# A change to a kernel

A Trainium2 kernel in raw Bass. Each change is traced through the code before it is run; then its result is given, and at the end why.

## The inputs

From the reference program:

~~~python
D_MODEL = 1024
BATCH = 1
SEQ = 256
DEPTH = 1
N_META = 16
RMS_EPS = 1e-6
N_HEADS = 16
HEAD_DIM = 64
ATTN_WIDTH = N_HEADS * HEAD_DIM
ROT_DIM = HEAD_DIM // 4
ROPE_THETA = 500000.0
IDX_HEADS = 8
IDX_DIM = 64
IDX_ROT_DIM = IDX_DIM // 4
TOPK_KEYS_MAX = 256
Q_BLOCK = 128
SSM_INNER = 2 * D_MODEL
SSM_HEAD_DIM = 64
SSM_HEADS = SSM_INNER // SSM_HEAD_DIM
SSM_GROUPS = 4
SSM_STATE = 128
CONV_WIDTH = 4
CONV_CH = SSM_INNER + 2 * SSM_GROUPS * SSM_STATE
CHUNK = 128
N_EXPERTS = 32
TOP_K = 4
EXPERT_FF = D_MODEL
SWIGLU_LIMIT = 7.0
SWIGLU_ALPHA = 1.702
N_BRANCH = 2
IN_SPLITS = (ATTN_WIDTH, ATTN_WIDTH, ATTN_WIDTH, IDX_HEADS * IDX_DIM, IDX_DIM, IDX_HEADS, SSM_INNER, SSM_INNER, SSM_GROUPS * SSM_STATE, SSM_GROUPS * SSM_STATE, SSM_HEADS, N_BRANCH * D_MODEL)
IN_WIDTH = sum(IN_SPLITS)
kernel_name = "hybrid_dsa_ssd_moe_block"
_drawn_inputs = setup_inputs
def setup_inputs(seed: int = 0) -> dict:
    key = jax.random.key(seed)
    ks = jax.random.split(key, 21)
    def nrm(k, shape, scale):
        return jax.random.normal(k, shape, jnp.float32) * scale
    dt0 = jnp.exp(jax.random.uniform(ks[6], (DEPTH, SSM_HEADS), jnp.float32) * (math.log(0.1) - math.log(0.001)) + math.log(0.001))
    return {
        'x': nrm(ks[0], (BATCH, SEQ, D_MODEL), 1.0),
        'meta_tokens': nrm(ks[1], (N_META, D_MODEL), 1.0),
        'norm1_g': 1.0 + nrm(ks[2], (DEPTH, D_MODEL), 0.05),
        'w_in': nrm(ks[3], (DEPTH, D_MODEL, IN_WIDTH), D_MODEL ** -0.5),
        'conv_w': nrm(ks[4], (DEPTH, CONV_WIDTH, CONV_CH), CONV_WIDTH ** -0.5),
        'conv_b': nrm(ks[5], (DEPTH, CONV_CH), 0.02),
        'dt_bias': dt0 + jnp.log(-jnp.expm1(-dt0)),
        'a_log': jnp.log(jax.random.uniform(ks[7], (DEPTH, SSM_HEADS), jnp.float32, 1.0, 16.0)),
        'd_skip': 1.0 + nrm(ks[8], (DEPTH, SSM_HEADS), 0.1),
        'ssm_norm_g': 1.0 + nrm(ks[9], (DEPTH, SSM_INNER), 0.05),
        'w_o_attn': nrm(ks[10], (DEPTH, ATTN_WIDTH, D_MODEL), ATTN_WIDTH ** -0.5),
        'w_o_ssm': nrm(ks[11], (DEPTH, SSM_INNER, D_MODEL), SSM_INNER ** -0.5),
        'w_out': nrm(ks[12], (DEPTH, D_MODEL, D_MODEL), D_MODEL ** -0.5),
        'norm2_g': 1.0 + nrm(ks[13], (DEPTH, D_MODEL), 0.05),
        'w_router': nrm(ks[14], (DEPTH, D_MODEL, N_EXPERTS), D_MODEL ** -0.5),
        'b_router': nrm(ks[15], (DEPTH, N_EXPERTS), 0.01),
        'w_gate_up': nrm(ks[16], (DEPTH, N_EXPERTS, D_MODEL, 2 * EXPERT_FF), D_MODEL ** -0.5),
        'b_gate_up': nrm(ks[17], (DEPTH, N_EXPERTS, 2 * EXPERT_FF), 0.02),
        'w_down': nrm(ks[18], (DEPTH, N_EXPERTS, EXPERT_FF, D_MODEL), EXPERT_FF ** -0.5),
        'b_down': nrm(ks[19], (DEPTH, N_EXPERTS, D_MODEL), 0.02),
        'final_g': 1.0 + nrm(ks[20], (D_MODEL,), 0.05),
    }
def setup_inputs(seed=0):
    import zlib
    import numpy as np
    out = dict(_drawn_inputs(seed))
    spreads = {}
    factors = {'b_gate_up': 5.693, 'b_down': 6.619}
    for name, (base, spread) in spreads.items():
        noise = np.random.default_rng([zlib.crc32(name.encode()), seed]).standard_normal(out[name].shape)
        drawn = base * np.exp(spread * noise) if base else spread * noise
        out[name] = jnp.asarray(drawn.astype(out[name].dtype))
    for name, factor in factors.items():
        out[name] = (out[name] * factor).astype(out[name].dtype)
    return out
~~~

## The kernel

This version passes the check below. Parts that the changes do not touch are left out, as marked.

~~~python
import math
import numpy as np
import concourse.bass as bass
from concourse import mybir
F32 = mybir.dt.float32
BF16 = mybir.dt.bfloat16
I32 = mybir.dt.int32
U32 = mybir.dt.uint32
ALU = mybir.AluOpType
ACT = mybir.ActivationFunctionType
AX = mybir.AxisListType
P = 128
D = 1024
# ... lines 14 to 16 left out
RT = SEQ // P
KD = D // P
HEADS, HD = 16, 64
# ... lines 20 to 27 left out
GH = SSM_HEADS // GROUPS
CONV_W = 4
CONV_TILES = (SSM_INNER + 2 * GROUPS * P) // P
EXPERTS = 32
TOP_K = 4
# ... lines 33 to 36 left out
SLOTS = 64
OVERFLOW_MAX = SEQ * TOP_K // SLOTS
MASKED = -3.0e38
PICKED = -3.3e38
UNROUTED = 1000.0
# ... lines 42 to 47 left out
BLOCKS = (["S"] + [f"X{i}" for i in range(6)] + [f"Z{i}" for i in range(4)] + ["QI", "K0", "K1", "V0", "V1", "Q0", "Q1"]
          + ["G2", "G3"] + [f"OS{i}" for i in range(4)] + ["G0", "G1", "OA0", "OA1", "WO0", "WO1"])
GATE_ORDER = (2, 3, 0, 1)
PAIRS = HEADS // 2
# ... lines 52 to 59 left out
def constants():
    part = np.arange(P)[:, None]
    free = np.arange(P)[None, :]
    inv = np.exp(np.float32(-math.log(ROPE_THETA)) * np.arange(HALF, dtype=np.float32) / np.float32(HALF)).astype(np.float32)
    ang = np.arange(T_ALL, dtype=np.float32)[:, None] * inv[None, :]
    table = np.concatenate([np.cos(ang), np.sin(ang)], axis=1).astype(np.float32)
    rope = np.zeros((P, 3, ROT), np.float32)
    rope[:, 0] = table[N_META:N_META + P]
    rope[:, 1] = table[N_META + P:]
    rope[:N_META, 2] = table[:N_META]
    block = np.arange(1, 4)[:, None]
    parts = {
# ... lines 72 to 78 stand in the diff
        "row_expert": part % EXPERTS,
        "rope": rope.reshape(P, -1),
        "codes": np.tile((EXPERTS * block + np.arange(EXPERTS)[None, :]).reshape(1, -1), (P, 1)),
        "thresholds": np.tile((SLOTS * block + 0 * np.arange(EXPERTS)[None, :]).reshape(1, -1), (P, 1)),
        "turns": np.tile(np.arange(OVERFLOW_MAX), (P, 1)),
# ... lines 84 to 88 left out
    return np.concatenate([a.astype(np.float32) for a in parts.values()], axis=1), where
def build(nc, x, x_t, cols_in, heads_in, w_small, w_blocks, w_router, b_router, w_gate_up, b_gate_up, w_down, b_down, final_g, out):
# ... lines 91 to 98 left out
    ident, tri_le, tri_lt, ones = cst("ident"), cst("tri_le"), cst("tri_lt"), mem("ones", P)[:, :]
    slots = cst("slots").rearrange("p (b s) -> p b s", b=4)
# ... lines 101 to 103 left out
    hrow = mem("hrow", RT * D)[:, :].rearrange("p (t d) -> p t d", t=RT)
# ... lines 105 to 126 left out
    def split(ap, a):
        return ap.rearrange("p (a b) -> p a b", a=a)
# ... lines 129 to 186 left out
    hn2 = split(carve(RT * D), RT)
# ... lines 188 to 192 left out
    logit, dense_w, routed, posm = (split(carve(2 * EXPERTS), 2) for _ in range(4))
    v8, idxf, e4, w4 = (split(carve(16), 2) for _ in range(4))
    idx8 = split(mem("idx8", 16, U32)[:, :], 2)
    pick = split(carve(2 * 4 * EXPERTS), 2)
    dwT = split(carve(2 * P), 2)
    rstat = carve(16)
# ... lines 199 to 204 left out
    xe_flat = hnT.rearrange("p k t -> p (k t)")[:, 0:512]
# ... lines 206 to 213 left out
    act, actT, xrow = upc, sig, y_sb
# ... lines 215 to 231 left out
    PS = nc.alloc_psum_tensor("ps", [P, 8, 512], F32)
    def bank(i):
        return PS[:, i, :]
# ... lines 235 to 276 left out
    sq2, rstd2, hn2_ok, hn2T_ps = sem("sq2"), sem("rstd2"), sem("hn2_ok"), sem("hn2T_ps")
    logit_ps, negv_ok, e4_ok, dense_ok, route_ps, route_ok = (sem(n) for n in (
        "logit_ps", "negv_ok", "e4_ok", "dense_ok", "route_ps", "route_ok"))
    routed_ok = sem("routed_ok")
    dwT_ok = sem("dwT_ok")
# ... lines 282 to 286 left out
    h2T_dve, h2T_act, wr_ok, count_ok = sem("h2T_dve"), sem("h2T_act"), sem("wr_ok"), sem("count_ok")
    hot_ok, bias_ps, xrow_ps2, xrow_sb, selw_ok = (sem(n) for n in ("hot_ok", "bias_ps", "xrow_ps2", "xrow_sb", "selw_ok"))
    sel_ok, selT_ps, selT_ok, xe_ps, xe_ok, gu_ps, gmin_ok, upc_ok, upg_ok, sig_ok, act_ok = (sem(n) for n in (
# ... lines 290 to 303 left out
    with block:
        @block.sync
        def _(sp):
# ... lines 307 to 329 left out
            for n, name in enumerate(BLOCKS):
# ... lines 331 to 339 left out
                if name == "WO0":
                    sp.wait_ge(pv_ps, PAIRS)
# ... lines 342 to 350 left out
                if name == "Q0":
                    sp.wait_ge(arg_ok, 3 * GROUPS)
                    sp.dma_start(hrow, x[0].rearrange("(t p) d -> p t d", p=P)).then_inc(hrow_in, 16)
# ... lines 354 to 365 left out
            def load_expert(u, e, peeled=False):
# ... lines 367 to 370 left out
                for kind, parts, load, freed, counts in (("gu", GU_PARTS, load_gate_up, gu_free, KD), ("dn", DN_PARTS, load_down, dn_free, 4)):
                    per = KD // parts
                    for i in range(parts):
# ... lines 374 to 381 left out
                        for n, part in enumerate(halves):
                            sp.wait_ge(freed, (u - ago) * counts + counts * (part[-1] + 1) // KD)
# ... lines 384 to 403 left out
            sp.wait_ge(hn2_ok, RT)
# ... lines 405 to 429 left out
        def _(pool):
# ... lines 431 to 433 left out
            for i in range(3):
# ... lines 435 to 437 left out
                pool.tensor_tensor(bias_raw, bias_raw, bias_part16, ALU.subtract).then_inc(bias_part, 1)
# ... lines 439 to 441 left out
            def add_squares(g):
                pool.wait_ge(ysq_ok, g + 1)
                pool.tensor_tensor(y_square[:, 0:512], y_square[:, 0:512], y_square[:, 512:1024], ALU.add).then_inc(ysq_sum, 1)
                pool.wait_ge(ysq_sum, 2 * g + 1)
                pool.tensor_tensor(y_square[:, 0:256], y_square[:, 0:256], y_square[:, 256:512], ALU.add).then_inc(ysq_sum, 1)
# ... lines 447 to 459 left out
        def _(pe):
            def turn(dst, src):
                return pe.transpose(dst, src, ident[0:src.shape[0], 0:src.shape[0]])
# ... lines 463 to 474 left out
            for j in range(CONV_TILES):
# ... lines 476 to 489 left out
                if j == 0:
                    pe.wait_ge(sums_ok, 4)
                    pe.matmul(bank(0)[:, 0:T_ALL], ones, squares[0][:, 0:T_ALL], start=True, stop=True).then_inc(sums_ps, 1)
# ... lines 493 to 512 left out
            def group_sums(g):
                pe.wait_ge(ysq_sum, 2 * g + 2)
                pe.wait_ge(xrow_ok, 3 * min(g + 2, GROUPS))
                pe.matmul(bank(4)[:, 0:SEQ], ones, y_square[:, 0:SEQ], start=True, stop=True).then_inc(gsum_ps, 1)
# ... lines 517 to 677 left out
            def filler(n):
                if n < 2:
                    pe.wait_ge(turn_ok, 3 + KD)
                    gate(n)
                elif n < 4:
                    pe.wait_ge(gate_ok, n - 1)
                    gate(n)
                elif n < 12:
                    if n < 6:
                        pe.wait_ge(gate_ok, n - 1)
                    elif 8 <= n < 10:
                        pe.wait_ge(os_ok, n - 7)
                    ssm_out(n - 4)
                else:
                    if n < 14:
                        pe.wait_ge(os_ok, n - 9)
                    else:
                        pe.wait_ge(gate_ok, n - 9)
                    gate(n - 8)
# ... lines 697 to 706 left out
            def turn_probs(p):
# ... lines 708 to 711 left out
                for o in range(2):
                    pe.wait_ge(prob_ok, 2 * p + o + 1)
                    pr = prob[:, (2 * p + o) % 4]
                    turn(bank(2 + o)[0:32, 384:512], pr[:, 0:32])
                    turn(bank(4 + p % 2)[0:32, 256 + P * o:384 + P * o], pr[:, 144:176])
                    for i, c in enumerate((16, 160, 288)):
                        mm = turn(bank(2 + o)[:, at(i)], pr[:, c:c + P])
# ... lines 719 to 729 left out
                mm.then_inc(pv_ps, 1)
            filler(0)
            pe.wait_ge(rope_ok, 6)
# ... lines 733 to 747 stand in the diff
                if t:
                    pe.wait_ge(gate_ok, 7 + c)
                for k in range(KD):
# ... lines 751 to 753 left out
            def turn_u(t):
                pe.wait_ge(u_ok, 2 * t + 2)
                for k in range(KD):
                    mm = turn(bank(2 * t + k // 4)[:, at(k % 4)], gates[:, t, P * k:P * k + P])
                mm.then_inc(uT_ps, 1)
            pe.wait_ge(attnT_ok, PAIRS)
# ... lines 760 to 773 left out
            def turn_rows(t, cs):
                pe.wait_ge(h2_ok, 2 * t + cs[-1] + 1)
                for c in cs:
                    for i in range(4):
                        k = 4 * c + i
                        mm = turn(bank(4 + 2 * t + c)[:, P * i:P * i + P], hrow[:, t, P * k:P * k + P])
# ... lines 780 to 790 left out
            def open_sum(t, c):
                return pe.matmul(bank(2 * t + c), ident, hrow[:, t, 512 * c:512 * c + 512], start=True, stop=False, skip_group_check=True)
# ... lines 793 to 805 left out
            open_sum(0, 0)
            router(1, 1)
            open_sum(0, 1)
# ... lines 809 to 821 stand in the diff
            def keep_warm(n, width=512):
                for i in range(n):
                    pe.matmul(bank(6)[:, 0:width], ident, cst("slots")[:, 0:width], start=True, stop=True)
            def down_bias(quarters):
                if quarters:
                    pe.wait_ge(bdn_in, 16)
                for n in quarters:
                    t, c = n // 2, n % 2
                    pe.matmul(bank(n), dwT[0:EXPERTS, t, :], bdn[0:EXPERTS, 512 * c:512 * c + 512],
                              start=False, stop=False, skip_group_check=True)
            quarters = [(b, a) for b in range(2) for a in range(2)]
            def gather(u):
                pe.wait_ge(hn2_ok, 2)
                pe.wait_ge(sel_ok, u + 1)
                for t in range(RT):
                    for c in range(2):
# ... lines 838 to 850 stand in the diff
                                   bias_parts[0:96, FF * b + 512 * a:FF * b + 512 * a + 512], start=True, stop=False)
                mm.then_inc(bias_ps, 1)
            def part_of(u, kind, i, peeled):
                if isinstance(u, int) and (u, kind, i) in held:
# ... lines 855 to 858 left out
                if isinstance(u, int) and u == FINE and part == (GU_PARTS if kind == "gu" else DN_PARTS) - 1 and 2 * (i % len(whole)) >= len(whole):
                    pe.wait_ge(late_half[kind], 16)
                    return None
                skipped = sum(whole <= set(parts) for e, parts in HELD.items() if not isinstance(u, int) or e < u) if peeled else 0
                more = 0 if isinstance(u, int) and u == 0 else 16 * 3 if kind == "dn" or part == 0 else 16
                pe.wait_ge((gu_in if kind == "gu" else dn_in)[part], (u - skipped) * 16 + 32 + more)
                return None
            def gate_up(u, peeled):
                for k in range(KD):
                    w = part_of(u, "gu", k, peeled)
                    w = w[0] if w else gu_chunk[k]
                    for b, a in quarters:
                        mm = pe.matmul(bank(4 + b)[64 * a:64 * a + 64, :], xe[:, 2 * (k % 4) + k // 4, :],
# ... lines 872 to 877 stand in the diff
                mm.then_inc(selT_ps, 1)
            def turn_act(u):
                pe.wait_ge(act_ok, u + 1)
                for j in range(4):
                    mm = turn(bank(4)[:, P * j:P * j + P], act[:, P * j:P * j + P])
                mm.then_inc(actT_ps, 1)
            def down(u, peeled):
                pe.wait_ge(actT_ok, u + 1)
                pe.wait_ge(selT_ok, u + 1)
                for kk in range(KD):
# ... lines 888 to 890 left out
                    for c in range(2):
                        mm = pe.matmul(bank(7)[64 * c:64 * c + 64, :], actT[:, P * j + SLOTS * a:P * j + SLOTS * a + SLOTS],
# ... lines 893 to 895 left out
            def scatter(done):
                pe.wait_ge(ysb_ok, done)
                for t in range(RT):
                    for c in range(2):
                        mm = pe.matmul(bank(2 * t + c), selT[64 * c:64 * c + 64, P * t:P * t + P], y_sb[64 * c:64 * c + 64, :],
                                       start=False, stop=False, skip_group_check=True)
                    mm.then_inc(scat_ps if t else scat_top_ps, 1)
            def prepare(u):
                gather(u)
                turn_tokens(u)
                start_bias(u)
            def unit(u, ahead, peeled=False, owed=True, biases=()):
# ... lines 908 to 914 left out
                else:
                    keep_warm(2)
                turn_act(u)
                if ahead:
                    turn_tokens(u + 1)
                else:
                    keep_warm(1, P)
                down(u, peeled)
# ... lines 923 to 936 stand in the diff
            unit(BIASED, True, biases=range(2))
            unit(BIASED + 1, True, biases=range(2, 4))
            with pe.Fori(BIASED + 2, LOOPED) as u:
# ... lines 940 to 950 left out
        def _(act_e):
            chain = [0]
            def link(ins):
                chain[0] += 1
                ins.then_inc(act_chain, 1)
                act_e.wait_ge(act_chain, chain[0])
            def act_f(o, i, f, **kw):
                return nc.scalar.activation(o, i, f, **kw)
            def copy(o, i):
                return nc.scalar.activation(o, i, ACT.Copy)
            act_e.wait_ge(zeroed, 3)
            act_f(stat[:, 9:10], stat[:, 8:9], ACT.Sqrt)
            for i in range(2):
                act_e.wait_ge(x_in[i], 16)
                act_f(squares[i], xT[:, 4 * i:4 * i + 4, :].rearrange("p k t -> p (k t)"), ACT.Square).then_inc(sq1, 1)
            act_e.wait_ge(sums_ps, 1)
            act_f(rstd_row, bank(0)[:, 0:T_ALL], ACT.Sqrt, scale=1.0 / D, bias=stat[:, 8:9]).then_inc(root1, 1)
# ... lines 968 to 971 left out
            link(act_f(dt_e, dt_n, ACT.Exp))
            act_e.wait_ge(vec_in, 16)
            act_f(ea_log, bc[:, 1, :], ACT.Exp)
            act_f(dt_l, dt_e, ACT.Ln, bias=ones[:, 0:1]).then_inc(dt_act, 1)
            for j in range(CONV_TILES):
                act_e.wait_ge(conv_ok, j + 1)
                act_f(xbcT[:, j, :], conv_acc[:, j % 3, :], ACT.Silu, bias=convb_col[j]).then_inc(xbc_ok, 1)
# ... lines 979 to 984 left out
                if j == 11:
                    act_e.wait_ge(acs_ps, 1)
                    copy(acs.rearrange("p a b -> p (a b)"), bank(0)[:, 0:128]).then_inc(dt_act, 1)
                    act_f(neg_acs.rearrange("p a b -> p (a b)"), bank(0)[:, 0:64], ACT.Copy, scale=-1.0)
# ... lines 989 to 991 left out
            def decay_exp(g, rows, first, last):
# ... lines 993 to 1008 left out
            def squared(g):
# ... lines 1010 to 1012 left out
                act_f(y_square, yT.rearrange("p j t -> p (j t)"), ACT.Square).then_inc(ysq_ok, 1)
            def rooted(g):
                act_e.wait_ge(gsum_ps, g + 1)
                act_e.wait_ge(*((ssmT_ok, 4 * g) if g else (sums_out, 16)))
                act_f(rstd_y, bank(4)[:, 0:SEQ], ACT.Sqrt, scale=1.0 / 512, bias=stat[:, 8:9]).then_inc(groot_ok, 1)
            for g in range(GROUPS):
# ... lines 1019 to 1031 left out
                for hf in range(2):
# ... lines 1033 to 1035 left out
                    act_f(gated[:, 512 * hf:512 * hf + 512], bank(6 + hf), ACT.Tanh, scale=0.5).then_inc(tanh_ok, 1)
# ... lines 1037 to 1046 left out
            def relu(n, banks, width):
# ... lines 1048 to 1050 left out
                act_f(split(relu_b[:, n % 2, 0:2 * width], 2), PS[:, banks:banks + 2, 0:width], ACT.Relu, scale=HD ** -0.5).then_inc(relu_ok, 1)
# ... lines 1052 to 1089 left out
            def gate_tanh(n):
                b, t = GATE_ORDER[n // 2], n % 2
                act_e.wait_ge(gate_ps, n + 1)
                act_f(gates[:, t, 512 * b:512 * b + 512], bank(6 + t), ACT.Tanh, scale=0.5).then_inc(gate_ok, 1)
            def filled(n):
                if n < 4:
                    gate_tanh(n)
                elif n >= 12:
                    gate_tanh(n - 8)
            def head_exp(h):
# ... lines 1100 to 1103 left out
                act_f(pr[:, 0:144], s[:, 0:144], ACT.Exp, scale=HD ** -0.5, bias=st[:, 2:3], accum_out=st[:, 4:5])
                act_f(pr[:, 144:416], s[:, 144:416], ACT.Exp, scale=HD ** -0.5, bias=st[:, 3:4], accum_out=st[:, 5:6]).then_inc(exp_s_ok, 1)
            def attn_copy(p):
                act_e.wait_ge(pv_ps, p + 1)
                copy(attnT[:, p, :], bank(4 + p % 2)[:, 0:SEQ]).then_inc(attnT_ok, 1)
            filled(0)
            queries_turned(2)
# ... lines 1111 to 1121 stand in the diff
                    act_e.wait_ge(pT_ps, 2 * p + o + 1)
                    if o:
# ... lines 1124 to 1130 stand in the diff
                copy(uT[:, 0:4, P * t:P * t + P], split(bank(2 * t), 4)).then_inc(uT_act, 1)
            def square(t, c):
                act_e.wait_ge(h2_ok, 2 * t + c + 1)
                act_f(junk[2 * t + c], hrow[:, t, 512 * c:512 * c + 512], ACT.Square, accum_out=rstat[:, 2 * t + c:2 * t + c + 1]).then_inc(sq2, 1)
# ... lines 1135 to 1137 left out
            act_f(stat[:, 10:11], stat[:, 8:9], ACT.Sqrt)
# ... lines 1139 to 1142 left out
            square(1, 1)
            rows_turned(1)
            act_e.wait_ge(rstd2, 1)
            act_f(rstat[:, 6:8], rstat[:, 6:8], ACT.Sqrt, scale=1.0 / D, bias=stat[:, 8:9]).then_inc(rstd2, 1)
# ... lines 1147 to 1157 stand in the diff
                copy(xrow, bank(6)).then_inc(xrow_sb, 1)
            def unit(u, ahead, last=False):
                act_e.wait_ge(selT_ps, u + 1)
                act_e.wait_ge(scat_ps, u + 1)
                copy(selT, bank(7)[:, 0:256]).then_inc(selT_ok, 1)
                act_e.wait_ge(gmin_ok, u + 1)
                act_f(sig, gmin, ACT.Sigmoid, scale=ALPHA).then_inc(sig_ok, 1)
                if ahead:
                    tokens_out(u + 1)
                act_e.wait_ge(actT_ps, u + 1)
                copy(actT, bank(4)).then_inc(actT_ok, 1)
                if not last:
# ... lines 1170 to 1176 stand in the diff
            for u in range(LOOPED, EXPERTS):
                unit(u, u < EXPERTS - 1, last=u == EXPERTS - 1)
            act_e.wait_ge(route_ok, 1)
            over = act_e.value_load(n_over[0:1, 0:1], min_val=0, max_val=OVERFLOW_MAX)
# ... lines 1181 to 1185 left out
            act_f(stat[:, 13:14], stat[:, 8:9], ACT.Sqrt)
            for t in range(RT):
                act_e.wait_ge(*((scat_ps, EXPERTS + 1) if t else (scat_top_ps, EXPERTS)))
                act_f(junk2[t], PS[:, 2 * t:2 * t + 2, :], ACT.Square, accum_out=rstat[:, t:t + 1]).then_inc(sq3, 1)
                act_e.wait_ge(sq3, t + 1)
                act_f(rstat[:, 2 + t:3 + t], rstat[:, t:t + 1], ACT.Sqrt, scale=1.0 / D, bias=stat[:, 8:9]).then_inc(root3, 1)
        @block.vector
        def _(dve):
            V = nc.vector
            chain = [0]
            def link(ins):
                chain[0] += 1
                ins.then_inc(dve_chain, 1)
                dve.wait_ge(dve_chain, chain[0])
            V.memset(small_t[:, 208:312], 0.0).then_inc(zeroed, 1)
            V.memset(stat[:, 8:9], EPS).then_inc(zeroed, 1)
            V.memset(ones, 1.0).then_inc(zeroed, 1)
# ... lines 1203 to 1208 left out
            for n in (4, 2, 1):
                other = squares[1][:, 0:4 * T_ALL] if n == 4 else squares[0][:, n * T_ALL:2 * n * T_ALL]
                V.tensor_tensor(squares[0][:, 0:n * T_ALL], squares[0][:, 0:n * T_ALL], other, ALU.add).then_inc(sums_ok, 2 if n == 1 else 1)
# ... lines 1212 to 1214 left out
            V.reciprocal(rstd_row, rstd_row).then_inc(rstd1, 1)
# ... lines 1216 to 1219 left out
            def conv(j):
# ... lines 1221 to 1224 left out
                if j < RAW:
                    link(V.tensor_tensor(unscaled[:, j, :], ps[:, 0:T_ALL], rstd_row, ALU.mult))
                    ps = unscaled[:, j, :]
                link(V.tensor_scalar(ca, ps[:, 0:T_ALL], conv_col[3][j], None, ALU.mult))
                for back in range(1, CONV_W):
                    i = V.scalar_tensor_tensor(out=ca[:, back:], in0=ps[:, 0:T_ALL - back], scalar=conv_col[3 - back][j],
                                               in1=ca[:, back:], op0=ALU.mult, op1=ALU.add)
                    if back < CONV_W - 1:
                        link(i)
                i.then_inc(conv_ok, 1)
            def decay_args(g, n):
                hs = slice(GH * g, GH * g + GH)
                rows, first, last, col = ((0, 0, 4, 0), (1, 0, GH, P), (0, 4, GH, 0))[n]
# ... lines 1238 to 1245 left out
            for j in range(CONV_TILES):
# ... lines 1247 to 1252 left out
                if j == RAW + 1:
                    dve.wait_ge(dt_act, 1)
                    V.scalar_tensor_tensor(out=dtv, in0=dt_x, scalar=0.0, in1=dt_l, op0=ALU.max, op1=ALU.add).then_inc(dt_dve, 1)
# ... lines 1256 to 1258 left out
                if j == 14:
                    dve.wait_ge(dt_act, 2)
                    V.tensor_tensor(to_end[0:32, :], acs[0:32, 3, :], acs[0:32, 2, :], ALU.subtract).then_inc(dt_dve, 1)
                if j in (21, 22, 23):
                    decay_args(0, j - 21)
            def decay_products(g):
                dve.wait_ge(cb_ps, g + 1)
                V.tensor_tensor(split(cb[:, 0:4 * P], 2)[:, :, 0:P], split(bank(3), 2)[:, :, 0:P],
                                tri_le.unsqueeze(1).broadcast_to([P, 2, P]), ALU.mult).then_inc(cb_masked, 1)
# ... lines 1268 to 1270 left out
                for n, (d, c, width) in enumerate(((decay0[:, 0:4, :], cb[:, 0:SEQ], SEQ), (decay1, cb[:, SEQ:SEQ + P], P),
                                                   (decay_meta, cb[:, 3 * P:3 * P + SEQ], SEQ), (decay0[:, 4:GH, :], cb[:, 0:SEQ], SEQ))):
                    dve.wait_ge(exp_ok, 4 * g + n + 1)
                    V.tensor_tensor(d, d, c.unsqueeze(1).broadcast_to([P, d.shape[1], width]), ALU.mult).then_inc(decay_ok, 1)
            def gate_z(g, hf):
                dve.wait_ge(tanh_ok, 2 * g + hf + 1)
                v = gated[:, 512 * hf:512 * hf + 512]
                V.scalar_tensor_tensor(out=v, in0=v, scalar=1.0, in1=bank(6 + hf), op0=ALU.add, op1=ALU.mult).then_inc(z_used, 1)
            def y_sum(g):
# ... lines 1280 to 1282 left out
                for j in range(4):
                    V.scalar_tensor_tensor(out=yT[:, j, :], in0=xbcT[:, 4 * g + j, N_META:T_ALL], scalar=skip_col[4 * g + j],
                                           in1=bank(j % 2)[:, SEQ * (j // 2):SEQ * (j // 2) + SEQ], op0=ALU.mult, op1=ALU.add).then_inc(y_read, 1)
# ... lines 1286 to 1307 left out
            def rope(v, tiles, n_heads, tab):
# ... lines 1309 to 1318 left out
                V.tensor_tensor(b, tmp[2], tmp[3], ALU.add).then_inc(rope_ok, 1)
# ... lines 1320 to 1328 left out
            def add_index_heads(n, t, heads_of):
                keys = P * (t + 1)
                dve.wait_ge(relu_ok, n + 1)
                for i in heads_of:
                    for o in range(2):
                        w = small[:, t, 64 + 2 * i + o:65 + 2 * i + o]
                        first = 512 * o + keys * (i - heads_of[0])
# ... lines 1336 to 1349 left out
            for t in range(RT):
# ... lines 1351 to 1353 left out
                link(V.tensor_tensor(work[:, t, keys - P:keys], score[:, t, keys - P:keys], cst("causal_neg"), ALU.add))
            for r in range(TOPK_KEYS // 8):
# ... lines 1356 to 1358 left out
                link(j)
# ... lines 1360 to 1362 left out
                link(j)
# ... lines 1364 to 1369 left out
            link(j)
            for t in range(RT):
                j = V.tensor_tensor(am[t][:, P * t:P * t + P], am[t][:, P * t:P * t + P], cst("causal"), ALU.mult)
            link(j)
            for t in range(RT):
                j = V.tensor_scalar(am[t], am[t], 1.0, 1.0e30, ALU.subtract, ALU.mult)
# ... lines 1376 to 1384 left out
            def head_scores(h):
# ... lines 1386 to 1389 left out
                link(V.tensor_tensor(s, bank(h % 2)[:, 0:416], amask, ALU.add))
                V.tensor_reduce(st[:, 0:1], s[:, 0:144], AX.X, ALU.max)
                link(V.tensor_reduce(st[:, 1:2], s[:, 144:416], AX.X, ALU.max))
                V.tensor_scalar(st[:, 2:4], st[:, 0:2], -(HD ** -0.5), None, ALU.mult).then_inc(s_ok, 1)
            def head_norm(h):
                dve.wait_ge(exp_s_ok, h + 1)
                st, pr = head_stat[:, h % 4], prob[:, h % 4]
                link(V.reciprocal(st[:, 6:8], st[:, 4:6]))
                V.tensor_scalar(pr[:, 0:144], pr[:, 0:144], st[:, 6:7], None, ALU.mult)
                V.tensor_scalar(pr[:, 144:416], pr[:, 144:416], st[:, 7:8], None, ALU.mult).then_inc(prob_ok, 1)
            def gated_ssm(t, c):
                dve.wait_ge(os_ps, 4 * c + t + 3)
                g = gates[:, t, D + 512 * c:D + 512 * c + 512]
                V.scalar_tensor_tensor(out=g, in0=g, scalar=1.0, in1=bank(6 + t), op0=ALU.add, op1=ALU.mult).then_inc(os_ok, 1)
            head_scores(0)
            head_scores(1)
            for p in range(PAIRS):
                head_norm(2 * p)
                head_norm(2 * p + 1)
# ... lines 1409 to 1417 stand in the diff
                for c in range(2):
                    g, s1 = (gates[:, t, at + 512 * c:at + 512 * c + 512] for at in (0, D))
                    dve.wait_ge(gate_ok, 8)
                    dve.wait_ge(oa_ps, 2 * t + c + 1)
                    link(V.scalar_tensor_tensor(out=g, in0=g, scalar=1.0, in1=bank(4 + 2 * t + c), op0=ALU.add, op1=ALU.mult))
                    dve.wait_ge(os_ok, 4)
                    V.tensor_tensor(g, g, s1, ALU.add).then_inc(u_ok, 1)
# ... lines 1425 to 1429 left out
            def residual(t, c):
                dve.wait_ge(hrow_in, 16)
                dve.wait_ge(wo_ps, 2 * t + c + 1)
                h = hrow[:, t, 512 * c:512 * c + 512]
                V.scalar_tensor_tensor(out=h, in0=bank(2 * t + c), scalar=0.5, in1=h, op0=ALU.mult, op1=ALU.add).then_inc(h2_ok, 1)
# ... lines 1435 to 1438 left out
            V.tensor_tensor(w_r, w_r, g2_cols.unsqueeze(2).broadcast_to([P, KD, EXPERTS]), ALU.mult).then_inc(wr_ok, 1)
# ... lines 1440 to 1446 left out
            V.tensor_tensor(rstat[:, 6:8], rstat[:, 0:4:2], rstat[:, 1:4:2], ALU.add).then_inc(rstd2, 1)
            dve.wait_ge(rstd2, 2)
            V.reciprocal(rstat[:, 6:8], rstat[:, 6:8]).then_inc(rstd2, 1)
            dve.wait_ge(rstd2, 3)
            dve.wait_ge(logit_ps, 2)
            for t in range(RT):
                j = V.scalar_tensor_tensor(out=logit[:, t, :], in0=bank(4 + 2 * t)[:, 0:EXPERTS], scalar=rstat[:, 6 + t:7 + t],
                                           in1=br_bc, op0=ALU.mult, op1=ALU.add)
            link(j)
# ... lines 1456 to 1462 stand in the diff
            link(V.tensor_copy(idxf, idx8))
            pick4 = pick.rearrange("p t (i e) -> p t i e", i=TOP_K)
# ... lines 1465 to 1480 stand in the diff
                for t in range(RT):
                    j = V.tensor_scalar(sel[:, t, :], slot_ids(b)[:, 0:SLOTS], posm[:, t, bass.ds(e, 1)], None, ALU.is_equal)
# ... lines 1483 to 1491 stand in the diff
                for t in range(RT):
                    j = V.tensor_scalar(selw[:, t, :], slot_ids(b), posm[:, t, bass.ds(e, 1)], dense_w[:, t, bass.ds(e, 1)],
                                        ALU.is_equal, ALU.mult)
# ... lines 1495 to 1503 left out
                V.scalar_tensor_tensor(out=upc, in0=upc, scalar=1.0, in1=gmin, op0=ALU.add, op1=ALU.mult).then_inc(upg_ok, 1)
                dve.wait_ge(upg_ok, u + 1)
                dve.wait_ge(sig_ok, u + 1)
                V.tensor_tensor(act, upc, sig, ALU.mult).then_inc(act_ok, 1)
# ... lines 1508 to 1522 stand in the diff
                unit(u, u, None, u < EXPERTS - 1)
            dve.wait_ge(dn_free, EXPERTS * 4)
            V.tensor_copy(y_sb, bank(7)).then_inc(ysb_ok, 1)
            over = dve.value_load(n_over[0:1, 0:1], min_val=0, max_val=OVERFLOW_MAX)
            with dve.If(over > 0):
                link(V.tensor_tensor_scan(seq[0:1, :], ones[0:1, 0:96], flags[0:1, :], 0.0, ALU.mult, ALU.add))
                link(V.tensor_tensor(seq[0:1, :], seq[0:1, :], flags[0:1, :], ALU.mult))
                link(V.tensor_scalar(seq[0:1, :], seq[0:1, :], 1.0, None, ALU.subtract))
                link(V.tensor_tensor(one_hot[0:1], seq[0:1, :].unsqueeze(1).broadcast_to([1, OVERFLOW_MAX, 96]),
                                     cst("turns")[0:1, :].unsqueeze(2).broadcast_to([1, OVERFLOW_MAX, 96]), ALU.is_equal))
                link(V.tensor_tensor(one_hot[0:1], one_hot[0:1], cst("codes")[0:1, :].unsqueeze(1).broadcast_to([1, OVERFLOW_MAX, 96]), ALU.mult))
                link(V.tensor_reduce(codes_f[0:1, :], one_hot[0:1], AX.X, ALU.add))
                V.tensor_copy(codes[0:1, :], codes_f[0:1, :]).then_inc(codes_ok, 1)
                dve.wait_ge(codes_ok, 1)
                with dve.Fori(0, over) as j:
# ... lines 1538 to 1540 left out
                    tokens_in(jj + EXPERTS)
# ... lines 1542 to 1544 left out
            for t in range(RT):
                dve.wait_ge(root3, t + 1)
                V.reciprocal(rstat[:, 4 + t:5 + t], rstat[:, 2 + t:3 + t]).then_inc(rstd3, 1)
                dve.wait_ge(rstd3, t + 1)
                V.scalar_tensor_tensor(out=split(final[:, t, :], 2), in0=PS[:, 2 * t:2 * t + 2, :], scalar=rstat[:, 4 + t:5 + t],
                                       in1=split(gf_bc, 2), op0=ALU.mult, op1=ALU.mult).then_inc(out_ok, 1)
_INS = ["x", "x_t", "cols_in", "heads_in", "w_small", "w_blocks", "w_router", "b_router", "w_gate_up", "b_gate_up", "w_down", "b_down", "final_g"]
def laid_out(inputs):
    w_in = np.asarray(inputs["w_in"])[0].reshape(KD, P, -1)
    o_ssm, o_attn, w_out = (np.asarray(inputs[n])[0] for n in ("w_o_ssm", "w_o_attn", "w_out"))
    def block(name):
        i = int(name[-1]) if name[-1].isdigit() else 0
        if name[:2] == "OS":
            return o_ssm[D * (i % 2):D * (i % 2) + D].reshape(KD, P, -1)[:, :, 512 * (i // 2):512 * (i // 2) + 512]
        if name[:2] in ("OA", "WO"):
            return (o_attn if name[:2] == "OA" else w_out).reshape(KD, P, -1)[:, :, 512 * i:512 * i + 512]
        base = {"X": C_X, "Z": C_Z, "K": C_K, "V": C_V, "Q": C_Q, "G": C_GATE}[name[0]]
        at = C_QI if name == "QI" else base + 512 * i
        return w_in[:, :, at:at + 512]
    def rows(a):
        return a.transpose(1, 0, 2).reshape(P, -1)
    gate_up = np.asarray(inputs["w_gate_up"])[0].reshape(EXPERTS, GU_PARTS, KD // GU_PARTS, P, 2 * FF)
    down = np.asarray(inputs["w_down"])[0].reshape(EXPERTS, DN_PARTS, KD // DN_PARTS, P, D)
    seq = np.concatenate([np.asarray(inputs["meta_tokens"]), np.asarray(inputs["x"])[0]], axis=0)
    columns = [np.asarray(inputs[n])[0].reshape(-1, P).T for n in ("conv_w", "conv_b", "norm1_g", "ssm_norm_g", "norm2_g")]
    columns.append(np.repeat(np.asarray(inputs["d_skip"])[0], HD).reshape(-1, P).T)
    heads = np.concatenate([np.asarray(inputs[n])[0] for n in ("dt_bias", "a_log")])
    blocks = [rows(block(name)) for name in BLOCKS[1:]]
    blocks[0] = blocks[0].reshape(P, KD, 4, P).transpose(0, 2, 1, 3).reshape(P, SLOT)
    return {
        **inputs,
        "x_t": seq.T.reshape(2, 4, P, T_ALL).transpose(0, 2, 1, 3).reshape(2, P, 4 * T_ALL),
        "cols_in": np.concatenate(columns, axis=1),
        "heads_in": np.broadcast_to(heads, (P, 64)),
        "w_small": rows(np.concatenate([w_in[:, :, C_KI:C_KI + 72], w_in[:, :, C_DT:C_DT + 32]], axis=2)),
# ... lines 1580 to 1598 left out
~~~

## The check

Each version is built for the chip and then run in the instruction-level simulator with its race detector on. The run must end, and the outputs must be finite and agree with the reference within bounds. A version can fail by a data race, a semaphore race, a deadlock, NaN or inf, wrong values, a read of memory that it has not written, or a refusal by the build. The simulator fills memory that was never written with NaN and refuses most reads of bytes that still belong to an earlier tile.

## Change 1, to the kernel above

~~~diff
--- before.py
+++ after.py
@@ -72,7 +72,7 @@
         "ident": (part == free),
         "tri_le": (part <= free),
         "tri_lt": (part < free),
-        "slots": np.tile((SLOTS * np.arange(4)[:, None] + free % SLOTS).reshape(1, -1), (P, 1)),
+        "slots": np.tile((UNROUTED + SLOTS * np.arange(4)[:, None] + free % SLOTS).reshape(1, -1), (P, 1)),
         "causal": (free <= part),
         "causal_neg": np.where(free <= part, 0.0, MASKED),
         "experts": np.tile(np.arange(EXPERTS), (P, 1)),
@@ -733,15 +733,16 @@
             turn_queries(4)
             turn_queries(6)
             scores(0)
+            filler(1)
             for p in range(PAIRS):
                 if p + 1 < PAIRS:
                     scores(p + 1)
-                filler(p + 1)
+                filler(p + 2)
                 if p:
                     values(p - 1)
                 turn_probs(p)
             values(PAIRS - 1)
-            for n in range(PAIRS + 1, 2 * PAIRS):
+            for n in range(PAIRS + 2, 2 * PAIRS):
                 filler(n)
             def attn_out(t, c):
                 loaded(pe, f"OA{c}")
@@ -809,13 +810,11 @@
             open_sum(1, 0)
             open_sum(1, 1).then_inc(scat_ps, 1)
             pe.wait_ge(routed_ok, 1)
-            pe.matmul(bank(6)[:, 0:32], tri_lt, routed[:, 0, :], start=True, stop=True)
-            pe.matmul(bank(6)[:, 32:64], ones, routed[:, 0, :], start=True, stop=False)
-            pe.matmul(bank(6)[:, 32:64], tri_lt, routed[:, 1, :], start=False, stop=True).then_inc(route_ps, 1)
-            def counts():
-                for t in range(RT):
-                    pe.matmul(bank(4)[:, 0:32], ones, routed[:, t, :], start=(t == 0), stop=(t == 1))
+            pe.matmul(bank(7)[:, 0:64], tri_lt, routed.rearrange("p t e -> p (t e)"), start=True, stop=True)
+            pe.matmul(bank(7)[:, 32:64], ones, routed[:, 0, :], start=False, stop=True, skip_group_check=True).then_inc(route_ps, 1)
+            def turn_weights():
                 pe.wait_ge(dense_ok, 1)
+                pe.wait_ge(count_ok, 1)
                 for t in range(RT):
                     mm = turn(bank(7)[0:EXPERTS, P * t:P * t + P], dense_w[:, t, :])
                 mm.then_inc(route_ps, 1)
@@ -838,13 +837,14 @@
                         mm = pe.matmul(bank(6)[64 * c:64 * c + 64, :], sel[:, t, :], hn2[:, t, 512 * c:512 * c + 512],
                                        start=(t == 0), stop=(t == RT - 1))
                 mm.then_inc(xrow_ps2, 1)
-            def turn_tokens(u):
+            def turn_tokens(u, into=5):
                 pe.wait_ge(xrow_sb, u + 1)
                 for j in range(4):
-                    mm = turn(bank(5)[:, P * j:P * j + P], xrow[:, P * j:P * j + P])
+                    mm = turn(bank(into)[:, P * j:P * j + P], xrow[:, P * j:P * j + P])
                 mm.then_inc(xe_ps, 1)
-            def start_bias(u):
-                pe.wait_ge(xe_ok, u + 1)
+            def start_bias(u, first=False):
+                if not first:
+                    pe.wait_ge(xe_ok, u + 1)
                 pe.wait_ge(hot_ok, u + 1)
                 for b, a in quarters:
                     mm = pe.matmul(bank(4 + b)[64 * a:64 * a + 64, :], one_expert[0:96, :],
@@ -872,6 +872,8 @@
                                        w[:, FF * b + 512 * a:FF * b + 512 * a + 512], start=False, stop=(k == KD - 1))
                     mm.then_inc(gu_free, 1)
             def turn_selection(u):
+                if isinstance(u, int) and u == 0:
+                    pe.wait_ge(dwT_ok, 1)
                 pe.wait_ge(selw_ok, u + 1)
                 for t in range(RT):
                     mm = turn(bank(7)[:, P * t:P * t + P], selw[:, t, :])
@@ -923,14 +925,14 @@
                 if ahead:
                     start_bias(u + 1)
             gather(0)
-            counts()
-            turn_tokens(0)
-            pe.wait_ge(xrow_sb, 1)
-            keep_warm(1)
             pe.wait_ge(bias_part, 6)
+            pe.matmul(bank(4)[:, 0:EXPERTS], ones, routed[:, 0, :], start=True, stop=False)
+            pe.matmul(bank(4)[:, 0:EXPERTS], ones, routed[:, 1, :], start=False, stop=True).then_inc(route_ps, 1)
+            turn_tokens(0, into=6)
             pe.wait_ge(count_ok, 1)
-            start_bias(0)
-            pe.wait_ge(dwT_ok, 1)
+            start_bias(0, first=True)
+            turn_weights()
+            pe.wait_ge(xe_ok, 1)
             unit(0, True, owed=False)
             with pe.Fori(1, BIASED) as u:
                 unit(u, True)
@@ -1111,11 +1113,12 @@
             queries_turned(3)
             head_exp(0)
             head_exp(1)
+            filled(1)
             for p in range(PAIRS):
                 if p + 1 < PAIRS:
                     head_exp(2 * p + 2)
                     head_exp(2 * p + 3)
-                filled(p + 1)
+                filled(p + 2)
                 if p:
                     attn_copy(p - 1)
                 for o in range(2):
@@ -1124,7 +1127,7 @@
                         copy(probT[0:N_META, :, 512:640], split(bank(4 + p % 2)[0:N_META, 256:512], 2))
                     copy(probT[:, o, 0:512], bank(2 + o)).then_inc(pT_ok, 1)
             attn_copy(PAIRS - 1)
-            for n in range(PAIRS + 1, 2 * PAIRS):
+            for n in range(PAIRS + 2, 2 * PAIRS):
                 filled(n)
             for t in range(RT):
                 act_e.wait_ge(uT_ps, t + 1)
@@ -1147,11 +1150,11 @@
             act_f(stat[:, 11:12], stat[:, 8:9], ACT.Exp)
             act_e.wait_ge(rstd2, 3)
             act_f(hn2[:, 0, :], hrow[:, 0, :], ACT.Copy, scale=rstat[:, 6:7]).then_inc(hn2_ok, 1)
+            act_f(hn2[:, 1, :], hrow[:, 1, :], ACT.Copy, scale=rstat[:, 7:8]).then_inc(hn2_ok, 1)
             act_e.wait_ge(negv_ok, 1)
             for t in range(RT):
                 i = act_f(e4[:, t, 0:4], v8[:, t, 0:4], ACT.Exp, bias=rstat[:, 8 + t:9 + t], accum_out=rstat[:, 10 + t:11 + t])
             i.then_inc(e4_ok, 1)
-            act_f(hn2[:, 1, :], hrow[:, 1, :], ACT.Copy, scale=rstat[:, 7:8]).then_inc(hn2_ok, 1)
             act_f(stat[:, 12:13], stat[:, 8:9], ACT.Sigmoid)
             def tokens_out(u):
                 act_e.wait_ge(xrow_ps2, u + 1)
@@ -1170,7 +1173,7 @@
                     act_e.wait_ge(dn_free, u * 4 + 4)
                     copy(y_sb, bank(7)).then_inc(ysb_ok, 1)
             tokens_out(0)
-            act_e.wait_ge(route_ps, 2)
+            act_e.wait_ge(route_ps, 3)
             copy(dwT[0:EXPERTS].rearrange("p a b -> p (a b)"), bank(7)[0:EXPERTS, 0:256]).then_inc(dwT_ok, 1)
             with act_e.Fori(0, LOOPED) as u:
                 unit(u, True)
@@ -1409,9 +1412,9 @@
                 if p + 1 < PAIRS:
                     head_scores(2 * p + 2)
                     head_scores(2 * p + 3)
-                if 5 <= p < 7:
+                if 4 <= p < 6:
                     dve.wait_ge(gate_ok, 4)
-                    gated_ssm(p - 5, 0)
+                    gated_ssm(p - 4, 0)
             gated_ssm(0, 1)
             gated_ssm(1, 1)
             for t in range(RT):
@@ -1456,7 +1459,6 @@
             for t in range(RT):
                 j = V.max(v8[:, t, :], logit[:, t, :])
             link(j)
-            V.tensor_scalar(rstat[:, 8:10], v8[:, :, 0:1].rearrange("p a b -> p (a b)"), -1.0, None, ALU.mult).then_inc(negv_ok, 1)
             for t in range(RT):
                 j = V.max_index(idx8[:, t, :], v8[:, t, :], logit[:, t, :])
             link(j)
@@ -1465,16 +1467,10 @@
             link(V.tensor_tensor(pick4, cst("experts").unsqueeze(1).unsqueeze(1).broadcast_to([P, 2, TOP_K, EXPERTS]),
                                  idxf[:, :, 0:TOP_K].unsqueeze(3).broadcast_to([P, 2, TOP_K, EXPERTS]), ALU.is_equal))
             V.tensor_reduce(routed, pick.rearrange("p t (i e) -> p t e i", i=TOP_K), AX.X, ALU.add).then_inc(routed_ok, 1)
-            dve.wait_ge(e4_ok, 1)
-            link(V.reciprocal(rstat[:, 10:12], rstat[:, 10:12]))
-            link(V.tensor_tensor(w4[:, :, 0:4], e4[:, :, 0:4], rstat[:, 10:12].unsqueeze(2).broadcast_to([P, 2, 4]), ALU.mult))
+            V.tensor_scalar(rstat[:, 8:10], v8[:, :, 0:1].rearrange("p a b -> p (a b)"), -1.0, None, ALU.mult).then_inc(negv_ok, 1)
             dve.wait_ge(routed_ok, 1)
-            link(V.tensor_tensor(pick4, pick4, w4[:, :, 0:TOP_K].unsqueeze(3).broadcast_to([P, 2, TOP_K, EXPERTS]), ALU.mult))
-            V.tensor_reduce(dense_w, pick.rearrange("p t (i e) -> p t e i", i=TOP_K), AX.X, ALU.add).then_inc(dense_ok, 1)
             dve.wait_ge(route_ps, 1)
-            dve.wait_ge(dense_ok, 1)
-            link(V.scalar_tensor_tensor(out=posm, in0=split(bank(6)[:, 0:64], 2), scalar=UNROUTED, in1=routed, op0=ALU.add, op1=ALU.mult))
-            link(V.tensor_scalar(posm, posm, UNROUTED, None, ALU.subtract))
+            link(V.scalar_tensor_tensor(out=posm, in0=split(bank(7)[:, 0:64], 2), scalar=UNROUTED, in1=routed, op0=ALU.add, op1=ALU.mult))
             def slot_ids(b):
                 return slots[:, 0, :] if b is None else slots[:, bass.ds(b, 1), :].rearrange("p b s -> p (b s)")
             def select(u, e, b):
@@ -1483,9 +1479,9 @@
                 j.then_inc(sel_ok, 1)
                 V.tensor_scalar(one_expert[0:96, :], cst("row_expert")[0:96, :].broadcast_to([96, SLOTS]),
                                 cst("experts")[0:96, bass.ds(e, 1)], None, ALU.is_equal).then_inc(hot_ok, 1)
-            def tokens_in(u):
+            def tokens_in(u, of=5):
                 dve.wait_ge(xe_ps, u + 1)
-                V.tensor_tensor(xe_flat.rearrange("p (j a s) -> p j a s", j=4, a=2), bank(5).rearrange("p (j a s) -> p j a s", j=4, a=2),
+                V.tensor_tensor(xe_flat.rearrange("p (j a s) -> p j a s", j=4, a=2), bank(of).rearrange("p (j a s) -> p j a s", j=4, a=2),
                                 g2_cols.rearrange("p (a j) -> p j a", a=2).unsqueeze(3).broadcast_to([P, 4, 2, SLOTS]),
                                 ALU.mult).then_inc(xe_ok, 1)
             def unit(u, e, b, ahead):
@@ -1508,15 +1504,21 @@
                 if ahead:
                     tokens_in(u + 1)
             select(0, 0, None)
+            dve.wait_ge(e4_ok, 1)
+            link(V.reciprocal(rstat[:, 10:12], rstat[:, 10:12]))
+            link(V.tensor_tensor(w4[:, :, 0:4], e4[:, :, 0:4], rstat[:, 10:12].unsqueeze(2).broadcast_to([P, 2, 4]), ALU.mult))
+            link(V.tensor_tensor(pick4, pick4, w4[:, :, 0:TOP_K].unsqueeze(3).broadcast_to([P, 2, TOP_K, EXPERTS]), ALU.mult))
+            V.tensor_reduce(dense_w, pick.rearrange("p t (i e) -> p t e i", i=TOP_K), AX.X, ALU.add).then_inc(dense_ok, 1)
             dve.wait_ge(route_ps, 2)
             V.tensor_copy(count[0:1, :], bank(4)[0:1, 0:32]).then_inc(count_ok, 1)
-            tokens_in(0)
+            tokens_in(0, of=6)
             dve.wait_ge(count_ok, 1)
             link(V.tensor_tensor(split(flags[0:1, :], 3), count[0:1, :].unsqueeze(1).broadcast_to([1, 3, EXPERTS]),
                                  split(cst("thresholds")[0:1, :], 3), ALU.is_gt))
             link(V.tensor_reduce(n_over_f[0:1, :], flags[0:1, :], AX.X, ALU.add))
             V.tensor_copy(n_over[0:1, :], n_over_f[0:1, :]).then_inc(route_ok, 1)
             dve.wait_ge(route_ok, 1)
+            dve.wait_ge(dense_ok, 1)
             with dve.Fori(0, LOOPED) as u:
                 unit(u, u, None, True)
             for u in range(LOOPED, EXPERTS):
~~~

### Trace

1. The diff, in order.
- `slots` constant: every id rises by `UNROUTED`, giving 1000..1255.
- PE attention loop: `filler(1)` moves before the loop, the loop runs `filler(p + 2)`, and the tail starts at `PAIRS + 2`. Banks 6/7; `gate_ok`, `os_ok`.
- PE routing: prefix sums move to bank 7 columns 0:64 in two matmuls. `counts` is split into inline count matmuls in bank 4 and `turn_weights` in bank 7.
- `turn_tokens(into)` and `start_bias(first)` gain parameters. The `dwT_ok` wait moves into `turn_selection` at u = 0.
- PE start: new order, and `route_ps` now reaches 3.
- ACT: `filled` shifts by one; `hn2[:, 1]` moves before the `negv_ok` wait; the `dwT` copy waits on `route_ps` 3.
- DVE: `gated_ssm` comes one pair earlier; `negv` comes later; the `posm` subtract goes; dense weights come after `select(0)`; `tokens_in(0, of=6)`; a late `dense_ok` wait.

2. Slot ids. `posm` was (pos + 1000)·routed − 1000: pos if routed, −1000 if not. It is now pos + 1000 or 0. The ids are 1000 + 64b + s, so block 0 holds 1000..1063 and block 3 ends at 1255, the value for pos = 255. An unrouted 0 matches no id. All values are small integers, exact in fp32. `thresholds` and `codes` are separate constants compared with counts, and remain right. `keep_warm` also reads `slots`, but its bank 6 result is junk that the next `start=True` overwrites. Equality is unchanged.

3. Filler order. PE trips: n = 1 before the loop, p = 0 gives 2, p = 4 gives 6, p = 7 gives 9, and the tail gives 10..15. Each n from 0 to 15 occurs once. ACT has the same list, so `gate_ps, n + 1` keeps its numbering. `filler(4)` at p = 2 waits `gate_ok` 3, supplied by `filled(2)` in ACT trip 0. `filler(5)` at p = 3 waits 4, supplied by `filled(3)` in trip 1.

4. Can `gated_ssm` deadlock? `gated_ssm(0, 0)` at DVE p = 4 waits `os_ps` 3. That needs `ssm_out(2)`, n = 6, in PE trip 4 after `scores(5)`. The DVE has already issued `head_scores` through 9 before waiting, and PE waits on nothing printed between. `gated_ssm(1, 0)` at p = 5 waits 4, n = 7, PE trip 5. `filler(8)` at PE p = 6 waits `os_ok` 1 and `filler(9)` at p = 7 waits 2, from DVE trips 4 and 5. Both producers lie earlier, so there is no cycle. Bodies of `ssm_out` and `scores` are left out, but their mutual order shifts uniformly.

5. Does `filler(1)` now hit a bank 7 reader? It follows `scores(0)` instead of `scores(1)`. The printed attention code uses banks 0/1 for scores, 2/3 and 4/5 for probabilities and values. `turn_queries` is left out, so its bank is not shown; `filler(0)` already holds bank 6 across those calls. `gate_tanh(1)` writes the gates only after `gate_ps` 2, which follows the query turns on PE; the skill's TensorE page has matmuls completing in program order. Nothing printed conflicts.

6. Prefix sums in bank 7. The first matmul, `start=True`, writes columns 0:64: tri_lt·routed0 and tri_lt·routed1. The second adds ones·routed0 to columns 32:64 with `start=False`. The Trainium skill's PSUM page says a matmul without `first_mm` adds where the bit is set; the first matmul set those columns. This equals the old sums. `routed` is one contiguous [P, 64] carve, so the flattened moving operand is legal, and `skip_group_check` covers the stopped group.

7. Who last read bank 7? `turn_rows(1, ...)` with c = 1 wrote it, and the copies to h2T read it. `router(1, 1)` consumes that copy before this point; its exact wait is left out, but the data use requires it. Next writer is `turn_weights`, which waits `dense_ok` 1. The DVE increments that after the linked `posm` read of bank 7. Closed. The transposes then write all of 0:256 on 32 partitions, and ACT copies exactly those after `route_ps` 3. The following write is `turn_selection(0)`, which waits `dwT_ok` 1. `unit(0, ...)` receives a Python int, so the guard is taken.

8. Banks 4, 5 and 6 at the start. `gather(0)` writes bank 6 after `sel_ok` 1, and the logit read of bank 6 was linked earlier on DVE. ACT copies it to `xrow` and increments `xrow_sb`; `turn_tokens(0, into=6)` waits for that before overwriting bank 6. `tokens_in(0, of=6)` waits `xe_ps` 1. The next bank 6 writes are in `unit(0)`, after `pe.wait_ge(xe_ok, 1)`. Bank 4 counts are read by DVE after `route_ps` 2, and `start_bias(0, first=True)` waits `count_ok` 1. Bank 5 no longer holds tokens, so skipping `xe_ok` loses nothing there; `xe` is needed only by `gate_up`, after the later wait. `hot_ok` and `bias_part` 6 cover the bias operands.

9. Waits around the start as a ring. PE: `route_ps` 1, then `sel_ok` 1 and `hn2_ok` 2. DVE: issues `negv`, waits `routed_ok` and `route_ps` 1, computes `posm`, selects. ACT: both `hn2`, `negv_ok`, e4, then `tokens_out(0)`. PE then counts (`route_ps` 2) and turns tokens. DVE: waits `e4_ok`, forms dense weights, waits `route_ps` 2, copies the count, takes tokens. PE: bias, dense turn (`route_ps` 3), `xe_ok` 1. ACT: waits 3 and copies `dwT`. Every wait has an earlier producer, and `route_ps` has one incrementing engine. No ring and no ambiguous count.

10. DVE data. `negv` reads `v8`, linked long before. The `pick4` multiply overwrites what the `routed` reduction reads, and `routed_ok` was waited before `posm`. The e4 sums in `rstat[:, 10:12]` are covered by `e4_ok`. The dense product reads linked `w4`. `unit` reads `dense_w` only after the added `dense_ok` wait. `select(0)` now writes `sel` and `one_expert` before `pick` is finished, and ACT may write `xrow` meanwhile. Their placement is left out; `pick`, `e4` and `w4` come from separate `carve` calls, and no printed alias joins them.

11. What did `hn2_ok` 2 imply? Formerly it followed `negv_ok` and so the logits; now it follows only `rstd2` 3. PE gather needs just the rows, and `rstat[:, 7:8]` is final at `rstd2` 3. SP also has `sp.wait_ge(hn2_ok, RT)`, with the loads behind it left out. If they overwrote router inputs or logit buffers, the earlier signal would leave a race. The obvious purpose is reuse of `hrow`, whose last ACT readers are exactly these copies. PE's last three `open_sum` reads of `hrow` were not ordered by the old `hn2_ok` either, since `negv_ok` needed only `logit_ps` 2. No printed line shows a clash.

12. Weighing. Arithmetic, bank hand-offs and wait order all close. The riskiest new access is the transposed tokens placed in bank 6, closed by `pe.wait_ge(xrow_sb, ...)` before it and `pe.wait_ge(xe_ok, 1)` after it. The residue is a possible race through the earlier `hn2_ok` or unseen aliases. The forecast is a pass.

Verdict before the run: it passes the check (chance of passing: 79 in 100).

### Result

The version passed the check. It also gave the right result on a Trainium2 chip.

## Why change 1 passed

A near version failed with a data race:

~~~text
PsumBankConflict: PSUM bank conflict (core 0): PE WRITE(ps) and the earlier Activation READ(ps) both use PSUM bank 7, partitions 0-31, and nothing orders them: the earlier instruction is Activation instruction #276 and engine PE is only synchronized with Activation instructions through #275.
Prior Instruction I-4312 : ACT Activation wait:S[route_ps]>=3 out=[dt.float32@arena_set+10080:[[16800, 32], [1, 256]]] in=[dt.float32@ps_set+3584:[[4096, 32], [1, 256]], 0, 1, 0] func=ActivationFunctionType.Copy  update:S[dwT_ok]++1
[cut]
~~~

From that version to this one:

~~~diff
--- before.py
+++ after.py
@@ -873,4 +873,6 @@
                     mm.then_inc(gu_free, 1)
             def turn_selection(u):
+                if isinstance(u, int) and u == 0:
+                    pe.wait_ge(dwT_ok, 1)
                 pe.wait_ge(selw_ok, u + 1)
                 for t in range(RT):
~~~

The riskiest hand-off is PSUM bank 7 after `turn_weights`. PE transposes `dense_w` into `bank(7)[0:EXPERTS, ...]` and raises `route_ps` to 3. ACT then copies `bank(7)[0:EXPERTS, 0:256]` into `dwT` and raises `dwT_ok`. PE's next printed write there is `turn_selection(0)`, whose other wait, `selw_ok`, is raised by the DVE and says nothing about the ACT copy. The change removed the old `pe.wait_ge(dwT_ok, 1)` before `unit(0, ...)`. The guarded wait in `turn_selection` replaces it, and `unit(0, True, owed=False)` passes a Python 0, so the guard is taken.

The near version lacked that wait. Its message names Activation #276, waiting for `route_ps` 3, reading at offset 3584 = 7 × 512 and updating `dwT_ok`: exactly this copy. PE was synchronized only through #275, likely the `xrow` copy that `turn_tokens` waits for. The printed part of the message does not name the PE instruction; likely it is the first transpose of `turn_selection(0)`.

The deciding rule is in the message: two engines in one bank and the same partitions need an order. The Trainium skill's PSUM page agrees, per bank and 32-partition quadrant, and reports a hardware error on collision. The near version on a chip: not run.

The trace in hindsight. The forecast was right. Step 7 decided it: it named `turn_selection(0)` as the next bank 7 writer after the `dwT` copy and closed it with `dwT_ok` 1. Step 4 is false in one number: "The DVE has already issued `head_scores` through 9". At p = 4 it issues `head_scores(2 * p + 2)` and `head_scores(2 * p + 3)`, so through 11, before `gated_ssm(0, 0)`; `scores(5)` precedes `filler(6)` on PE, so the conclusion holds. Step 2 is wrong that `codes` is compared with counts: only `thresholds` is, while `codes` is multiplied into `one_hot`; neither is built from `slots`, so both remain right. Steps 4, 5, 7, 8, 10 and 11 leaned on left-out lines: `ssm_out`, `turn_queries`, the router's wait, part of `unit`, buffer placement and the SP loads behind `hn2_ok`. The pass settles those doubts for the checker.

To carry over. When a wait is moved later to let a PSUM bank be reused, find the next write to that bank by the other engine and check that it waits for the last reader's own semaphore or for something else that implies this reader has finished, not merely for the data it is about to write.
